# A change to a kernel

A Trainium2 kernel in raw Bass. Each change is traced through the code before it is run; then its result is given, and at the end why.

## The inputs

From the reference program:

~~~python
D_MODEL = 2048
BATCH = 1
SEQ = 256
DEPTH = 1
HEAD_DIM = 128
N_MIX_HEADS = D_MODEL // HEAD_DIM
A_HEADS = N_MIX_HEADS // 4
B_HEADS = (N_MIX_HEADS - A_HEADS) // 2
C_HEADS = N_MIX_HEADS - A_HEADS - B_HEADS
A_DK = HEAD_DIM
A_DV = HEAD_DIM
A_W = A_HEADS * A_DK
B_W = B_HEADS * HEAD_DIM
C_W = C_HEADS * HEAD_DIM
MIX_W = A_W + B_W + C_W
IN_SPLITS = [A_W, A_W, A_W, A_W, B_W, B_W, B_W, B_HEADS, C_W, C_W, C_W]
IN_COLS = sum(IN_SPLITS)
A_CHUNK = 64
B_Q_BLOCK = 128
C_BLOCK = 256
C_TOPK = 3
C_Q_BLOCK = 64
D_FF = 5632
CONV_W = 3
PLE_DIM = 256
EPS = 1e-6
TINY = 1e-30
NEG = -1e30
MIX_WIDTH = D_MODEL
BLOCK = 128
SWA_HEADS = 16
SWA_KV_HEADS = 2
SWA_HEAD_DIM = 64
SWA_GROUP = SWA_HEADS // SWA_KV_HEADS
WINDOW = 128
REL_BUCKETS = 32
REL_MAX_DIST = 128
MLA_HEADS = 8
MLA_Q_RANK = 384
MLA_KV_RANK = 128
MLA_NOPE_DIM = 128
MLA_ROPE_DIM = 64
MLA_V_DIM = 128
MLA_QK_DIM = MLA_NOPE_DIM + MLA_ROPE_DIM
ROPE_THETA = 10000.0
D_FF_2 = 4 * D_MODEL
OFF_SWA_Q = 0
def setup_inputs(seed=0):
    out = dict(first_inputs(seed))
    for name, value in second_inputs(seed + 1).items():
        if name != "x":
            out[name + "_2"] = value
    return out
def setup_inputs(seed=0):
    import zlib
    import numpy as np
    out = dict(_drawn_inputs(seed))
    spreads = {}
    factors = {'attn_norm': 3.946,
     'fox_bf': 4.395,
     'hgrn_onorm': 8.0,
     'fox_qnorm': 8.0,
     'fox_knorm': 8.0,
     'moba_qnorm': 8.0,
     'moba_knorm': 8.0,
     'ffn_norm': 4.233,
     'conv_b': 8.0,
     'ple_norm': 64.0,
     'b_mod_2': 5.096,
     'attn_norm_g_2': 8.0,
     'swa_sinks_2': 200.0,
     'rel_bias_2': 12.301,
     'mla_q_norm_g_2': 31.587,
     'mla_kv_norm_g_2': 38.469,
     'mlp_norm_g_2': 22.836,
     'final_norm_g_2': 21.845}
    for name, (base, spread) in spreads.items():
        noise = np.random.default_rng([zlib.crc32(name.encode()), seed]).standard_normal(out[name].shape)
        drawn = base * np.exp(spread * noise) if base else spread * noise
        out[name] = __import__('jax').numpy.asarray(drawn.astype(out[name].dtype))
    for name, factor in factors.items():
        out[name] = (out[name] * factor).astype(out[name].dtype)
    return out
~~~

## The kernel

This version passes the check below. Parts that the changes do not touch are left out, as marked.

~~~python
from contextlib import ExitStack
import numpy as np
import concourse.bass as bass
from concourse import mybir
F32 = mybir.dt.float32
F32R = mybir.dt.float32r
ACT = mybir.ActivationFunctionType
ALU = mybir.AluOpType
AX = mybir.AxisListType
P = 128
T = 256
DM = 2048
KB = DM // P
# ... lines 14 to 17 left out
A_H, B_H, C_H = 4, 6, 6
D_FF = 5632
D_FF2 = 8192
SWA_H, SWA_D, SWA_KV = 16, 64, 2
MLA_H, MLA_N, MLA_R = 8, 128, 64
MLA_QR, MLA_KVR = 384, 128
REL = 32
# ... lines 25 to 27 left out
CH = 8
# ... lines 29 to 35 left out
U_IN2 = 16
U_UQ, U_UKV = 3, 2
U_FFN2 = 2 * D_FF2 // P
UNITS = U_A + U_B + U_C + 2 * U_OUT + U_FFN1 + U_PLEP + U_PLEG + U_IN2 + U_UQ + U_UKV + 2 * U_OUT + U_FFN2
RAW = 4
HS = 4
LOOK = 3
NMOD = 2 * 6 * KB
MOD_SLOTS = 2
COLS = {}
# ... lines 46 to 61 left out
        before = dict(self.n)
# ... lines 63 to 83 left out
def build(nc, a):
    ctx = ExitStack()
    with ctx:
        base = [16512]
        def at(name, shape, off_kb, dt=F32):
            return nc.alloc_sbuf_tensor_at(name, shape, dt, offset=base[0] + int(off_kb * 1024))
        def sem(name):
            return ctx.enter_context(nc.semaphore(name))
        raw = at("raw", [P, RAW, 2048], 0)
        wh = at("wh", [P, HS, 1024], 32, F32R)
# ... lines 94 to 100 stand in the diff
        xc = at("xc", [P, KB // 2, 2, T], 128, F32R)
# ... lines 102 to 104 left out
        gsig = at("gsig", [P, A_H, T], 128)
# ... lines 106 to 112 stand in the diff
        dist = at("dist", [P, T], 182)
# ... lines 114 to 123 left out
        T0 = 187.5
# ... lines 125 to 141 left out
        vt = at("vt", [P, 2, 8 * P], T0 + 9)
        gtmp = at("gtmp", [B_H, T], T0 + 17)
# ... lines 144 to 157 stand in the diff
        hs2 = [at("hs2a", [P, CH, 2, T], 64, F32R), at("hs2b", [P, CH, 2, T], 128, F32R)]
        rstd_b = at("rstd_b", [P, T + 2], 146)
# ... lines 160 to 164 left out
        PS = [ctx.enter_context(nc.psum_tensor(f"ps{i}", [P, 512], F32)) for i in range(8)]
        rel_dram = nc.dram_tensor("rel_rows", [SWA_H, 384], F32, kind="Internal").ap()
        c_dram = nc.dram_tensor("c_silu", [KB, P], F32, kind="Internal").ap()
        s_raw = [sem(f"raw_loaded{i}") for i in range(RAW)]
        s_round, s_split, s_used, s_evac = map(sem, ("hi_rounded", "lo_ready", "half_used", "block_taken"))
        s_modl = [sem(f"mod_loaded{i}") for i in range(MOD_SLOTS)]
        s_modu, s_mod = sem("mod_used"), sem("mod_ready")
        s_dch = sem("dve_chain")
        s_par, s_p, s_c, s_hm, s_cs, s_cact = map(sem, (
            "params_loaded", "p_loaded", "c_loaded", "hmask_loaded", "cossin_loaded", "c_exp_ready"))
        s_crow, s_cw, s_cb = map(sem, ("c_silu_ready", "c_silu_written", "c_spread"))
        s_x = [sem(f"x_loaded{g}") for g in range(4)]
        s_w0, s_const = sem("first_half_loaded"), sem("constants_loaded")
# ... lines 178 to 183 stand in the diff
        s_ha, s_hv, s_hp = map(sem, ("hgrn_act", "hgrn_dve", "hgrn_pe"))
        s_hsq, s_hss, s_hrms, s_hr, s_hb, s_hn, s_qk = map(sem, (
            "head_squares", "head_square_sums", "head_rms", "head_rstd", "head_rstd_spread",
            "head_normed", "qk_ready"))
        s_vT, s_vt, s_fa, s_fv = map(sem, ("v_transposed", "v_tokens", "gate_act", "gate_dve"))
        s_sc, s_lg, s_nm, s_ex, s_pr, s_tr, s_pt, s_pv, s_oe = map(sem, (
            "scores_ready", "scores_taken", "neg_max_ready", "exp_ready", "probs_ready",
            "probs_transposed", "probsT_copied", "pv_ready", "out_taken"))
        s_rl, s_rp, s_rr, s_rw, s_rb = map(sem, (
            "rel_loaded", "rel_rows_psum", "rel_rows_sbuf", "rel_rows_written", "bias_loaded"))
        s_pm, s_kvr = map(sem, ("rope_swapped", "rope_done"))
# ... lines 195 to 198 left out
        cols = lambda name: par[:, COLS[name][0]:COLS[name][0] + COLS[name][1]]
        col = lambda name, k=0: par[:, COLS[name][0] + k:COLS[name][0] + k + 1]
        SH1, SC1, G1, SH2, SC2, G2 = (mod[:, KB * i:KB * (i + 1)] for i in range(6))
        GAIN = {**{n: cols(n) for n in ("attn", "ffn", "ple")}, "attn2": gmod[:, 0:KB], "mlp2": gmod[:, KB:2 * KB]}
        FIRST = {}
        u0 = b0 = 0
        for name, nu, nb in (("A", U_A, 16), ("B", U_B, 19), ("C", U_C, 18), ("out", U_OUT, 16), ("outb", U_OUT, 16),
                             ("ffn1", U_FFN1 - KB // 4, 2 * (D_FF // P) + KB * NC1), ("plep", U_PLEP, 8),
                             ("down1", KB // 4, KB), ("pleg", U_PLEG, 16),
                             ("in2", U_IN2, 16), ("uq", U_UQ, 6), ("ukv", U_UKV, 8),
                             ("out2", U_OUT, 16), ("out2b", U_OUT, 16), ("ffn2", U_FFN2, NC2 * (CH + KB))):
# ... lines 210 to 214 left out
        J_FOX, J_MOBA, J_SWA, J_MLA = 0, B_H, B_H + C_H, B_H + C_H + SWA_H
        J_END = J_MLA + MLA_H
        N_ATTN, N_FFN, N_PLE, N_ATTN2, N_MLP2, N_FINAL = range(6)
# ... lines 218 to 224 stand in the diff
        def gemm_blocks(kind, h):
            if kind == "full":
# ... lines 227 to 233 left out
        XPAIR = [xs[:, k, :, :] for k in range(KB)]
        XFFN = XPAIR[0:8] + [xc[:, k, :, :] for k in range(8)]
# ... lines 236 to 242 stand in the diff
        SCALED["in2"] = SCALED["pleg"] + U_PLEG
        SCALED["ffn2"] = SCALED["in2"] + U_IN2
        hpairs = lambda buf, n=CH: [buf[:, j, :, :] for j in range(n)]
        MOD_UNIT = 5
        JOB_LAG = 3
# ... lines 248 to 267 stand in the diff
        spread = lambda j, n: ident[0:n, j:j + 1].to_broadcast([n, P])
        part = lambda t: slice(P * t, P * (2 * t + 1))
        keys = lambda t: P * (t + 1)
        def fox_job(h):
            sel = ident[0:B_H, h:h + 1]
            return dict(scores=lambda t: [(sec[:, S0 + h, qt(t)], sec[:, S0 + B_H + h, 0:keys(t)]),
                                          (fnp[:, 0, qt(t)], sel.to_broadcast([B_H, keys(t)])),
                                          (sel.to_broadcast([B_H, P]), fnp[:, 1, 0:keys(t)])],
                        bias=causal, scale=1.0, slope=None, sink=None,
                        v=[vt[:, q, h * P:(h + 1) * P] for q in range(2)], rows=slice(0, P), out=mix[:, A_H + h, :])
        def moba_job(h):
# ... lines 279 to 294 stand in the diff
        def mla_job(h):
            r = slice(MLA_R * (h % 2), MLA_R * (h % 2) + MLA_R)
            return dict(scores=lambda t: [(lat[:, QN + h, qt(t)], lat[:, KN + h, 0:keys(t)]),
                                          (lat[r, QR + h // 2, qt(t)], sec2[r, KR, 0:keys(t)])],
                        bias=causal, scale=(MLA_N + MLA_R) ** -0.5, slope=None, sink=None,
# ... lines 300 to 332 left out
        def _(pool):
            pool.dma_start(crow[:, :], a["c"]).then_inc(s_c, 16)
            pool.wait_ge(s_raw[1], 16)
            for n in range(MOD_SLOTS):
                pool.dma_start(modraw[:, n, :], a["wmod"][n, :, :]).then_inc(s_modl[n], 16)
# ... lines 338 to 341 left out
            with pool.Fori(0, POOL_MODS // MOD_SLOTS - 1) as i:
                for n in range(MOD_SLOTS):
                    pool.wait_ge(s_modu, i * MOD_SLOTS + n + 1)
# ... lines 345 to 365 stand in the diff
            def unit(kind, src, xwait=None, between=None, joined=False):
                for half in range(2):
                    if between:
                        between(half)
                    hh, b = c.n["h"], c.n["b"]
                    pe.wait_ge(s_split, c.val("h", hh + 1))
# ... lines 372 to 400 left out
            def early_sums(n, i, at):
                if i in at:
                    square_sums(n, at.index(i))
# ... lines 404 to 420 left out
            def v_transposes(n, v, g):
                if g >= 2:
                    pe.wait_ge(s_vt, n + g - 1)
                for q in range(2):
                    for t in range(2):
                        m = nc.tensor.transpose(PS[6 + g % 2][:, (2 * t + q) * P:(2 * t + q + 1) * P],
                                                v[:, 2 * g + q, qt(t)], ident[:, :])
                m.then_inc(s_vT, 1)
# ... lines 429 to 525 left out
            def eights(name, src, between, n):
                for u in range(U_OUT):
                    unit("eight", src[0:8], XS[name] if u == 0 else None, lambda q: between(2 * u + q))
                for u in range(U_OUT):
                    unit("eight", src[8:16], XS[name] + 8 if u == 0 else None,
                         lambda q: early_sums(n, 2 * u + q, SUM_EIGHT))
# ... lines 532 to 550 left out
            for _ in range(2 * U_PLEP):
# ... lines 552 to 563 left out
                m.then_inc(s_used, 1)
                c.n["h"] += 1
                c.n["b"] += 2
            pe.wait_ge(s_h, CH * NC1 + CH_LAST)
# ... lines 568 to 637 stand in the diff
                    job_step(J_MLA, mla_job, MLA_H, j)
            eights("mix2", XMIX["out2"], mla, N_MLP2)
            pe.wait_ge(s_sh, 4)
            ups(XD, name="mlp2", late_sums=N_MLP2, joined=True)
            ups(XD, joined=True)
            pe.wait_ge(s_xs, XS["mlp2n"] + KB)
# ... lines 644 to 654 left out
        def _(act):
# ... lines 656 to 682 left out
            def half_copy(tmps):
# ... lines 684 to 688 left out
                nc.scalar.activation(tmps[:, n % slots, :], PS[c.n["b"] % 4][:, T:2 * T], ACT.Copy).then_inc(s_hc, 1)
# ... lines 690 to 692 left out
            low_half_a = lambda: half_copy(tk_a)
# ... lines 694 to 704 stand in the diff
                nc.scalar.activation(sq[:, g % 2, :, :], x[:, 4 * g:4 * g + 4, :], ACT.Square).then_inc(s_sq, 1)
# ... lines 706 to 719 left out
            def shift_hi(n, shift):
                act.wait_ge(s_mod, n + 1)
                nc.scalar.activation(xd[:, :, 0, T:T + 2], shift.unsqueeze(2).to_broadcast([P, KB, 2]), ACT.Copy
                                     ).then_inc(s_sh, 1)
# ... lines 724 to 728 left out
            def his(phase, dsts, srcs):
                act.wait_ge(s_used, 2 * FIRST[phase][0])
                for d, s in zip(dsts, srcs):
                    nc.scalar.activation(d[:, 0, :], s, ACT.Copy).then_inc(s_yh, 1)
# ... lines 733 to 854 left out
            def moba(i):
# ... lines 856 to 858 left out
                for j in moba_steps(i):
# ... lines 860 to 867 stand in the diff
                his(phase, XMIX[phase][8:], [mix[:, k, :] for k in range(8, KB)])
                b = FIRST[phase][1] + KB
                def second(i):
                    if i:
                        act.wait_ge(s_evac, b + i)
                        hi_x(into_next, [i - 1])
                    early_squares(n, i, SQ_EIGHT, 4, lambda g: act.wait_ge(s_evac, b + 4 * g + 4))
# ... lines 875 to 960 left out
            def sigmoid(j):
                act.wait_ge(s_scl, SCALED["pleg"] + j + 1)
                nc.scalar.activation(yf[:, j % 2, :], yf[:, j % 2, :], ACT.Sigmoid).then_inc(s_ps, 1)
            c.n["b"] = FIRST["pleg"][1]
            def shifted(j):
                if j == 1:
                    act.wait_ge(s_used, 2 * FIRST["pleg"][0])
                    shift_hi(0, SH1)
# ... lines 969 to 977 stand in the diff
            sigmoid(U_PLEG - 1)
            for k in (KB - 2, KB - 1):
                act.wait_ge(s_pled, k + 1)
# ... lines 981 to 1029 stand in the diff
            def downs2(first):
                step(first)
                steps(KB // 2 - 1)
            def relu2(n):
                y, u = c.n["y"], up[:, n % 2, :]
                add_bias("ffn2", n, u, ACT.Relu)
                act.wait_ge(s_evac, FIRST["ffn2"][1] + n + 1)
# ... lines 1037 to 1042 stand in the diff
            def ffn2_body(first):
# ... lines 1044 to 1058 left out
        def _(dve):
            c = Counts(dve, h=0, b=0, c=0, m=0, g=0, y=0, l=0, t=0)
            def link(*ins):
                for i in ins:
                    i.then_inc(s_dch, 1)
                c.n["c"] += len(ins)
                dve.wait_ge(s_dch, c.val("c", c.n["c"]))
# ... lines 1066 to 1070 left out
            def half(before=None, after=None):
                if before:
                    dve.wait_ge(s_used, c.val("h", c.n["h"]))
                    before()
                sub(c.n["h"] + LOOK)
                if after:
                    after()
                c.n["h"] += 1
            def tail(before):
                dve.wait_ge(s_used, c.val("h", c.n["h"]))
                before()
# ... lines 1082 to 1113 left out
            def mods(n, where=None):
                dst = modp if where is None else modt
                for j in range(n):
                    m = c.n["m"]
                    v = 16 * (m // 2 + 1)
                    dve.wait_ge(s_modl[m % 2], v + c.i * (8 * c.per["m"]) if c.per else v)
                    o = m if where is None else where + j
                    nc.vector.tensor_tensor_reduce(out=modraw[:, m % 2, :], in0=modraw[:, m % 2, :],
                                                   in1=cb[:, (m % 2) * 1024:(m % 2 + 1) * 1024],
                                                   scale=1.0, scalar=0.0, op0=ALU.mult, op1=ALU.add,
                                                   accum_out=dst[:, o:o + 1]).then_inc(s_modu, 1)
                    c.n["m"] += 1
            def fulls(n, ev, nmod=lambda j: 0, between=lambda i: None, late=0):
                for j in range(n):
                    half((lambda: ev(j - 1)) if j > late else None, after=lambda: between(2 * j))
# ... lines 1129 to 1145 stand in the diff
                             after=lambda: (second(i) if part else between(i)))
                    tail(lambda: add_blocks([KB - 1], gate))
                lo_x(into_next, [KB - 1])
                square_adds(n, 3)
            def lo_x(name, ks):
                for k in ks:
                    dve.wait_ge(s_yh, XS[name] + k + 1)
# ... lines 1153 to 1155 left out
            def shift_lo(n, shift):
                dve.wait_ge(s_sh, 2 * n + 1)
                nc.vector.tensor_tensor(xd[:, :, 1, T:T + 2], shift.unsqueeze(2).to_broadcast([P, KB, 2]),
                                        xd[:, :, 0, T:T + 2].bitcast(F32), ALU.subtract).then_inc(s_sh, 1)
            def take_rstd(phase, j, by):
                if j >= 2:
                    dve.wait_ge(s_evac, FIRST[phase][1] + j - 1)
                nc.vector.tensor_tensor(tb[:, j % 2, :], bank()[:, 0:T + 2], by[:, :], ALU.mult).then_inc(s_scl, 1)
            def lo(ready, pair, src, shift=None):
                dve.wait_ge(s_yh, ready + 1)
                hi = pair[:, 0, :].bitcast(F32)
                if shift is None:
                    m = nc.vector.tensor_tensor(pair[:, 1, :], src, hi, ALU.subtract)
                else:
                    m = nc.vector.scalar_tensor_tensor(pair[:, 1, :], src, shift, hi, ALU.add, ALU.subtract)
                m.then_inc(s_xs, 1)
# ... lines 1172 to 1187 left out
                    nc.vector.scalar_tensor_tensor(yn[:, k % 4, :], x[:, k, :], GAIN["mlp2"][:, k:k + 1], rstd[:, 0:T],
                                                   ALU.mult, ALU.mult).then_inc(s_yn, 1)
# ... lines 1190 to 1211 left out
                            m = nc.vector.scalar_tensor_tensor(prob[:, J % 3, part(t)], s, d["scale"], b, ALU.mult, ALU.add)
# ... lines 1213 to 1485 left out
            def mod_parts(n0, n1):
                part = modp[:, 2 * n0 * KB:2 * n1 * KB].rearrange("p (n a) -> p n a", a=2)
                m = mod[:, n0 * KB:n1 * KB]
                link(nc.vector.tensor_tensor(m, part[:, :, 0], part[:, :, 1], ALU.add))
                link(nc.vector.tensor_tensor(m, m, cols("bmod")[:, n0 * KB:n1 * KB], ALU.add))
            def gained(n, scale, weight):
                g = gmod[:, n * KB:(n + 1) * KB]
# ... lines 1493 to 1500 stand in the diff
                    square_adds(N_PLE, 3)
# ... lines 1502 to 1507 stand in the diff
                if j >= 4:
# ... lines 1509 to 1521 left out
            def swa(i):
                if i == 1:
                    square_adds(N_ATTN2, 3)
# ... lines 1525 to 1573 stand in the diff
                take(up[:, j % 2, :])
                dve.wait_ge(s_evac, c.val("b", c.n["b"]))
# ... lines 1576 to 1582 left out
            def first_half(n):
# ... lines 1584 to 1586 left out
                if n == 3:
                    h_lo(hs2[0], 0)
# ... lines 1589 to 1594 stand in the diff
            for n in range(2 * CH):
                half((lambda: relu_in(n - 1)) if n > 2 else None, after=lambda: first_half(n))
# ... lines 1597 to 1613 left out
def kernel(**inputs):
# ... lines 1615 to 1620 left out
    def tiles(m):
        k, n = m.shape
        return m.reshape(k // P, P, n // P, P).transpose(2, 1, 0, 3)
    w = np.zeros((UNITS, P, 2, 8, P), f32)
    at = [0]
    def put(t, per_half):
        b, _, k, _ = t.shape
        if per_half == 0:
            w[at[0]:at[0] + b] = t.reshape(b, P, 2, 8, P)
            at[0] += b
        else:
            t = t.reshape(b // (2 * per_half), 2, per_half, P, k, P).transpose(0, 3, 1, 2, 4, 5)
            n = t.shape[0]
            w[at[0]:at[0] + n, :, :, 0:per_half * k] = t.reshape(n, P, 2, per_half * k, P)
            at[0] += n
# ... lines 1636 to 1645 left out
    gate, up, down = (i[k][0] for k in ("w_gate", "w_up", "w_down"))
# ... lines 1647 to 1654 left out
    put(tiles(i["w_ple_gate"][0]), 0)
    w2 = i["w_in_2"][0]
# ... lines 1657 to 1669 stand in the diff
    for c in range(NC2 + 2):
# ... lines 1671 to 1701 left out
    oneh = (np.arange(REL + 1)[:, None] == bucket[None, :]).astype(f32)
    rel = np.concatenate([i["rel_bias_2"], np.full((1, SWA_H), NEG, f32)], axis=0)
    half = MLA_R // 2
# ... lines 1705 to 1707 left out
    cossin = np.stack([np.cos(ang), sign * np.sin(ang)], axis=1).astype(f32)
    swap = np.where(np.arange(P) % MLA_R < half, np.arange(P) + half, np.arange(P) - half)
    perm = (np.arange(P)[:, None] == swap[None, :]).astype(f32)
# ... lines 1711 to 1728 left out
~~~

## The check

Each version is built for the chip and then run in the instruction-level simulator with its race detector on. The run must end, and the outputs must be finite and agree with the reference within bounds. A version can fail by a data race, a semaphore race, a deadlock, NaN or inf, wrong values, a read of memory that it has not written, or a refusal by the build. The simulator fills memory that was never written with NaN and refuses most reads of bytes that still belong to an earlier tile.

## Change 1, to the kernel above

~~~diff
--- before.py
+++ after.py
@@ -94,7 +94,7 @@
         wl = at("wl", [P, HS, 1024], 48, F32R)
         modraw = at("modraw", [P, MOD_SLOTS, 1024], 64)
         cb = at("cb", [P, 2048], 72)
-        tbias = at("tbias", [P, SWA_H, T], 64)
+        tbias = at("tbias", [P, SWA_H, T], 112)
         x = at("x", [P, KB, T], 80)
         xs = at("xs", [P, KB, 2, T], 96, F32R)
         mix = at("mix", [P, KB, T], 128)
@@ -106,7 +106,8 @@
         sec = at("sec", [P, 37, T], 144)
         xd = at("xd", [P, KB, 2, T + 2], 148, F32R)
         sec2 = at("sec2", [P, 16, T], 96)
-        lat = at("lat", [P, 20, T], 148)
+        lat = at("lat", [P, 28, T], 148)
+        xlat = at("xlat", [P, 4, 2, T], 136, F32R)
         S0, S1 = 0, 19
         ident = at("ident", [P, P], 181)
         ones = at("ones", [P, P], 181.5)
@@ -144,14 +145,14 @@
         fnp = at("fnp", [B_H, 2, T], T0 + 18)
         hsq = at("hsq", [P, 2, 512], T0)
         hrs = at("hrs", [2 * B_H, T], T0 + 4)
-        hsq4 = at("hsq4", [P, 4, T], T0)
-        hvr = at("hvr", [P, 2, T], T0 + 4)
+        hsq4 = at("hsq4", [P, 4, T], 136)
+        hvr = at("hvr", [P, 2, T], 142)
         cossin = at("cossin", [P, 2, T], T0 + 17)
         perm = at("perm", [P, P], T0 + 19)
         rtmp = at("rtmp", [P, 2, T], T0 + 3)
-        relb = at("relb", [REL + 1, SWA_H], T0)
-        oneh = at("oneh", [REL + 1, 384], T0 + 8.5)
-        rrow = at("rrow", [SWA_H, 384], T0 + 10)
+        relb = at("relb", [REL + 1, SWA_H], 180.5)
+        oneh = at("oneh", [REL + 1, 384], T0 + 12)
+        rrow = at("rrow", [SWA_H, 384], T0 + 13.5)
         up = at("up", [P, 2, T], 144)
         yf = at("yf", [P, 2, T], 146)
         hs = at("hs", [P, CH, 2, T], 148, F32R)
@@ -178,6 +179,7 @@
         s_hc, s_scl, s_tap = sem("low_half_copied"), sem("block_scaled"), sem("last_tap_ready")
         s_ones = sem("ones_ready")
         s_sh = sem("shift_split")
+        s_ch, s_cl = sem("latent_hi_ready"), sem("latent_pair_ready")
         s_sq, s_sqh, s_sqs, s_ssq, s_rms, s_yn, s_yh, s_xs = map(sem, (
             "squares_ready", "squares_halved", "squares_added", "square_sums", "rms_ready", "normed",
             "x_hi_ready", "x_pair_ready"))
@@ -218,7 +220,7 @@
         XS = {}
         n = 0
         for name, k in (("attn", 16), ("mix", 16), ("ffn", 16), ("p", 2), ("ple", 16), ("attn2", 16),
-                        ("cq", 4), ("mix2", 16), ("mlp2", 16), ("mlp2n", 16)):
+                        ("mix2", 16), ("mlp2", 16), ("mlp2n", 16)):
             XS[name] = n
             n += k
         RSTD = {n: rstd_a if n == N_ATTN else rstd_b if n == N_ATTN2 else rstd for n in range(6)}
@@ -236,7 +238,7 @@
         XP = [px[:, k, :, :] for k in range(2)]
         XD = [xd[:, k, :, :] for k in range(KB)]
         XOF = {"attn": XPAIR, "ffn": XFFN, "ple": XPAIR, "attn2": XD, "mlp2": XD}
-        XLAT = XPAIR[8:12]
+        XLAT = [xlat[:, k, :, :] for k in range(4)]
         XMIX = {"out": XPAIR, "out2": XPAIR[8:16] + XPAIR[0:8]}
         SCALED = {"B": U_A, "C": U_A + U_B, "out": U_A + U_B + U_C,
                   "pleg": U_A + U_B + U_C + 2 * (D_FF // P)}
@@ -248,20 +250,20 @@
         LEVELS = LVL + [128]
         FOX_V, FOX_J, MOBA_N = 8, 13, 2 * U_C - 8
         MOBA_J = 1
-        REL_AT, LAT, SWA_J = 7, 12, 20
-        IN2_HALVES = 2 * (U_IN2 + U_UQ + U_UKV)
-        MLA_J = 5
+        REL_AT, VT_AT, LAT, SWA_EARLY, SWA_J = 24, 8, 21, 6, 10
+        MLA_J = 2
         SQ_EIGHT, SQ_QUAD, SQ_PLE = 5, 3, 10
         SUM_EIGHT, SUM_QUAD, SUM_PLE = (9, 13), (7,), (14, 22, 30)
         def share(n, i, first, end):
             i, m = i - first, end - first
             return range(n * i // m, n * (i + 1) // m) if 0 <= i < m else ()
         normed_in = lambda u: share(KB, u, 3, 14)
-        IN2_MODS = 14
-        POOL_MODS = (NMOD - IN2_MODS + 1) // 2 * 2
+        LATE_MODS = 14
+        POOL_MODS = NMOD - LATE_MODS
         fox_steps = lambda i: share(B_H + JOB_LAG, i, FOX_J, MOBA_N)
         moba_steps = lambda i: share(C_H + JOB_LAG, i, MOBA_J, 2 * U_OUT)
-        swa_steps = lambda i: share(SWA_H + JOB_LAG, i, SWA_J, IN2_HALVES)
+        SWA_STEP = [SWA_J + 2 * s if s < SWA_EARLY else LAT + 2 + s - SWA_EARLY for s in range(SWA_H + JOB_LAG)]
+        swa_steps = lambda i: [s for s, at_half in enumerate(SWA_STEP) if at_half == i]
         mla_steps = lambda i: share(MLA_H + JOB_LAG, i, MLA_J, 2 * U_OUT)
         qt = lambda t: slice(t * P, (t + 1) * P)
         into = lambda j, n: strip[:, 2 * B_H - 1 - j:2 * B_H - 1 - j + n]
@@ -279,16 +281,18 @@
             return dict(scores=lambda t: [(sec[:, S1 + h, qt(t)], sec[:, S1 + C_H + h, 0:keys(t)])],
                         bias=dist, scale=None, slope=SLOPES[h], sink=None,
                         v=[vt[:, q, h * P:(h + 1) * P] for q in range(2)], rows=slice(0, P), out=mix[:, A_H + B_H + h, :])
-        CQ, CKV, KR, SWA_K, SWA_V, SWA_Q = 0, 3, 4, 5, 7, 8
-        QN, QR, KN = 0, 8, 12
-        _dst = [lat[:, q:q + 2, :] for q in range(0, KN + MLA_H, 2)] + [mix[:, 8 + q:10 + q, :] for q in range(0, MLA_H, 2)]
+        SWA_V, SWA_K, SWA_Q, CQ, CKV, KR = 0, 1, (3, 4, 5, 10, 11, 12, 13, 14), 6, 9, 15
+        QN, QR, KN, VN = 0, 8, 12, 20
         LATENT_BANKS = [1] * (2 * U_UQ) + [2] * (2 * U_UKV)
+        _dst = [lat[:, o + q:o + q + 2, :].rearrange("p a t -> p (a t)")
+                for o, n in ((QR, 4), (QN, 8), (VN, 8), (KN, 8)) for q in range(0, n, 2)]
         LATENT_DST = [_dst[sum(LATENT_BANKS[:n]):sum(LATENT_BANKS[:n + 1])] for n in range(len(LATENT_BANKS))]
-        ROPE = [lat[:, QR + q, :] for q in range(4)] + [sec2[:, KR, :]]
+        ROPE = [sec2[:, KR, :]] + [lat[:, QR + q, :] for q in range(4)]
+        ROPE_AT = 2
         def swa_job(h):
             r = slice(SWA_D * (h % 2), SWA_D * (h % 2) + SWA_D)
             kv = h // (SWA_H // SWA_KV)
-            return dict(scores=lambda t: [(sec2[r, SWA_Q + h // 2, qt(t)], sec2[r, SWA_K + kv, 0:keys(t)])],
+            return dict(scores=lambda t: [(sec2[r, SWA_Q[h // 2], qt(t)], sec2[r, SWA_K + kv, 0:keys(t)])],
                         bias=tbias[:, h, ::-1], scale=SWA_D ** -0.5, slope=None, sink=col("sink", h),
                         v=[vt[:, 0, q * P + kv * SWA_D:q * P + (kv + 1) * SWA_D] for q in range(2)],
                         rows=r, out=mix[r, h // 2, :])
@@ -345,21 +349,25 @@
                     pool.dma_start(modraw[:, n:n + 1, :],
                                    a["wmod"][bass.ds(i * MOD_SLOTS + (MOD_SLOTS + n), 1), :, :]
                                    .rearrange("a p n -> p a n")).then_inc(s_modl[n], 16)
-            pool.wait_ge(s_sqs, 4 * N_ATTN2 + 4)
+            def mod_loads(m0, m1):
+                for m in range(m0, m1):
+                    pool.wait_ge(s_modu, m - MOD_SLOTS + 1)
+                    pool.dma_start(modraw[:, m % MOD_SLOTS, :], a["wmod"][m, :, :]).then_inc(s_modl[m % MOD_SLOTS], 16)
+            pool.wait_ge(s_xs, XS["p"] + 2)
             pool.dma_start(relb[:, :], a["rel"]).then_inc(s_rl, 16)
             pool.dma_start(oneh[:, :], a["oneh"]).then_inc(s_rl, 16)
-            for m in range(POOL_MODS, NMOD):
-                pool.wait_ge(s_modu, m - MOD_SLOTS + 1)
-                pool.dma_start(modraw[:, m % MOD_SLOTS, :], a["wmod"][m, :, :]).then_inc(s_modl[m % MOD_SLOTS], 16)
+            mod_loads(POOL_MODS, POOL_MODS + MOD_SLOTS)
             pool.wait_ge(s_rr, 1)
             pool.dma_start(rel_dram, rrow[:, :]).then_inc(s_rw, 16)
             pool.wait_ge(s_rw, 16)
-            pool.wait_ge(s_modu, NMOD)
+            pool.wait_ge(s_used, 2 * FIRST["in2"][0])
             for g in range(4):
                 src = bass.AP(tensor=rel_dram.tensor, offset=g * 4 * 384, ap=[[1, P], [384, 4], [1, T]])
                 pool.dma_start(tbias[:, 4 * g:4 * g + 4, :], src).then_inc(s_rb, 16)
+            pool.wait_ge(s_ssq, 4 * N_ATTN2 + 4)
             pool.dma_start(cossin[:, :, :], a["cossin"]).then_inc(s_cs, 16)
             pool.dma_start(perm[:, :], a["perm"]).then_inc(s_cs, 16)
+            mod_loads(POOL_MODS + MOD_SLOTS, NMOD)
         @block.tensor
         def _(pe):
             c = Counts(pe, h=0, b=0, hp=0)
@@ -568,70 +576,78 @@
             c.n["hp"] += CH_LAST
             for u in range(KB // 4):
                 unit("quad", hpairs(hs, CH_LAST), between=lambda q: early_sums(N_PLE, 2 * u + q, SUM_QUAD))
+            def pleg(i):
+                early_sums(N_ATTN2, i, SUM_PLE)
+                if i == REL_AT:
+                    pe.wait_ge(s_rl, 32)
+                    nc.tensor.matmul(PS[5][0:SWA_H, 0:384], relb[:, :], oneh[:, :], start=True, stop=True).then_inc(s_rp, 1)
             for u in range(U_PLEG):
-                unit("full", XPAIR, XS["ple"] if u == 0 else None, lambda q: early_sums(N_ATTN2, 2 * u + q, SUM_PLE))
+                unit("full", XPAIR, XS["ple"] if u == 0 else None, lambda q: pleg(2 * u + q))
                 for g in ((1, 2), (3,))[u] if u < 2 else ():
                     square_sums(N_PLE, g)
             def swa(i):
                 if i == 4:
                     square_sums(N_ATTN2, 3)
-                if i == REL_AT:
-                    pe.wait_ge(s_rl, 32)
-                    pe.wait_ge(s_rms, N_ATTN2 + 1)
-                    nc.tensor.matmul(PS[4][0:SWA_H, 0:384], relb[:, :], oneh[:, :], start=True, stop=True).then_inc(s_rp, 1)
-                if i == LAT + 2:
+                if i == VT_AT:
                     pe.wait_ge(s_rr, 1)
-                    pe.wait_ge(s_hsq, 13)
-                    for k in range(3):
-                        m = nc.tensor.matmul(PS[4][:, 0:T], ones[:, :], hsq4[:, k, :], start=k == 0, stop=k == 2)
-                    m.then_inc(s_hss, 1)
-                    nc.tensor.matmul(PS[5][:, 0:T], ones[:, :], hsq4[:, 3, :], start=True, stop=True).then_inc(s_hss, 1)
-                if i == SWA_J - 2:
                     pe.wait_ge(s_evac, FIRST["in2"][1] + SWA_V + 1)
                     for t in range(2):
                         m = nc.tensor.transpose(PS[7][:, qt(t)], sec2[:, SWA_V, qt(t)], ident[:, :])
                     m.then_inc(s_vT, 1)
+                if i == LAT + 1:
+                    pe.wait_ge(s_hsq, 13)
+                    pe.wait_ge(s_oe, J_SWA + SWA_EARLY - JOB_LAG)
+                    for k in range(3):
+                        m = nc.tensor.matmul(PS[7][:, 0:T], ones[:, :], hsq4[:, k, :], start=k == 0, stop=k == 2)
+                    m.then_inc(s_hss, 1)
+                    nc.tensor.matmul(PS[7][:, T:2 * T], ones[:, :], hsq4[:, 3, :], start=True, stop=True).then_inc(s_hss, 1)
                 for j in swa_steps(i):
                     if j == 0:
                         pe.wait_ge(s_vt, 7)
+                    if j == SWA_EARLY:
                         pe.wait_ge(s_hrms, 4)
                     if j % 2 == 0 and j < SWA_H:
-                        pe.wait_ge(s_evac, FIRST["in2"][1] + SWA_Q + j // 2 + 1)
+                        pe.wait_ge(s_evac, FIRST["in2"][1] + SWA_Q[j // 2] + 1)
                     job_step(J_SWA, swa_job, SWA_H, j)
             pe.wait_ge(s_sh, 2)
             for u in range(U_IN2):
                 unit("full", XD, XS["attn2"] if u == 0 else None, lambda q: swa(2 * u + q), True)
-            pe.wait_ge(s_xs, XS["cq"] + 4)
+            pe.wait_ge(s_cl, 3)
             for n in range(2 * (U_UQ + U_UKV)):
                 swa(2 * U_IN2 + n)
-                hh, b = c.n["h"], c.n["b"]
+                r = n - ROPE_AT
+                if 0 <= r < len(ROPE):
+                    if r == 0:
+                        pe.wait_ge(s_cs, 32)
+                        pe.wait_ge(s_lg, J_MLA)
+                    if r >= 2:
+                        pe.wait_ge(s_kvr, r - 1)
+                    pe.wait_ge(s_evac, FIRST["uq"][1] + (r + 1) // 2)
+                    nc.tensor.matmul(PS[4 + r % 2][:, 0:T], perm[:, :], ROPE[r], start=True, stop=True).then_inc(s_pm, 1)
+                if n == 2 * U_UQ:
+                    pe.wait_ge(s_cl, 4)
+                hh, b, nb = c.n["h"], c.n["b"], LATENT_BANKS[n]
                 pe.wait_ge(s_split, hh + 1)
                 src = XLAT[0:3] if n < 2 * U_UQ else XLAT[3:4]
-                for q in range(LATENT_BANKS[n]):
-                    pe.wait_ge(s_evac, b + q - 3)
+                for q in range(nb):
+                    pe.wait_ge(s_evac, b - 3 if nb == 1 else b - 2)
                     for r in range(2):
                         out = PS[(b + q) % 4][:, r * T:(r + 1) * T]
                         for k, pair in enumerate(src):
-                            w = slice(((2 * q + r) * len(src) + k) * P, ((2 * q + r) * len(src) + k + 1) * P)
-                            hi, lo = wh[:, hh % HS, w], wl[:, hh % HS, w]
+                            t = (2 * q + r) * len(src) + k
+                            hi, lo = wh[:, hh % HS, t * P:(t + 1) * P], wl[:, hh % HS, t * P:(t + 1) * P]
                             nc.tensor.matmul(out, hi, pair[:, 0, :], start=k == 0, stop=False)
                             nc.tensor.matmul(out, hi, pair[:, 1, :], start=False, stop=False)
                             m = nc.tensor.matmul(out, lo, pair[:, 0, :], start=False, stop=k == len(src) - 1)
                 m.then_inc(s_used, 1)
                 c.n["h"] += 1
-                c.n["b"] += LATENT_BANKS[n]
+                c.n["b"] += nb
             def mla(i):
                 if i == 0:
-                    pe.wait_ge(s_cs, 32)
                     pe.wait_ge(s_evac, FIRST["out2"][1])
                     pe.wait_ge(s_oe, J_MLA)
-                if i < len(ROPE):
-                    if i >= 2:
-                        pe.wait_ge(s_kvr, i - 1)
-                    nc.tensor.matmul(PS[4 + i % 2][:, 0:T], perm[:, :], ROPE[i],
-                                     start=True, stop=True).then_inc(s_pm, 1)
                 if i < MLA_H // 2:
-                    v_transposes(7, mix[:, 8:16, :], i)
+                    v_transposes(7, lat[:, VN:VN + MLA_H, :], i)
                 for j in mla_steps(i):
                     if j == 0:
                         pe.wait_ge(s_kvr, len(ROPE))
@@ -694,11 +710,11 @@
             def steps(n):
                 for _ in range(n):
                     step()
-            def takes(b, dsts):
+            def latent_take(n):
+                b, q = FIRST["uq"][1] + sum(LATENT_BANKS[:n]), LATENT_BANKS[n] - 1
                 act.wait_ge(s_used, c.n["h"])
                 act.wait_ge(s_evac, b)
-                for n, dst in enumerate(dsts):
-                    nc.scalar.activation(dst.rearrange("p a t -> p (a t)"), PS[(b + n) % 4][:, :], ACT.Copy).then_inc(s_evac, 1)
+                nc.scalar.activation(LATENT_DST[n][q], PS[(b + q) % 4][:, :], ACT.Copy).then_inc(s_evac, 1)
             def squares(n, g):
                 if 4 * n + g >= 2:
                     act.wait_ge(s_sqs, 4 * n + g - 1)
@@ -860,8 +876,9 @@
                     job_step(J_MOBA, moba_job, C_H, j)
             low_half_a()
             def eights(phase, first_done, jobs_done, between, n, into_next, mixed, begin=None):
-                act.wait_ge(s_oe, first_done)
-                his(phase, XMIX[phase], [mix[:, k, :] for k in range(8)])
+                if first_done:
+                    act.wait_ge(s_oe, first_done)
+                    his(phase, XMIX[phase], [mix[:, k, :] for k in range(8)])
                 for u in range(U_OUT):
                     step(between=lambda q: between(2 * u + q))
                 act.wait_ge(s_oe, jobs_done)
@@ -969,9 +986,13 @@
                 for k in (0, 1) if j == 3 else (j - 2,) if j > 3 else ():
                     act.wait_ge(s_pled, k + 1)
                     hi_x("attn2", [k])
+            def rel_rows(i):
+                if i == REL_AT + 1:
+                    act.wait_ge(s_rp, 1)
+                    nc.scalar.activation(rrow[:, :], PS[5][0:SWA_H, 0:384], ACT.Copy).then_inc(s_rr, 1)
             for j in range(U_PLEG):
                 step((lambda: sigmoid(j - 1)) if j > 2 else (lambda: root(N_PLE)) if j == 2 else None,
-                     lambda q: ((shifted(j) if q else None),
+                     lambda q: ((shifted(j) if q else None), rel_rows(2 * j + q),
                                 early_squares(N_ATTN2, 2 * j + q, SQ_PLE, 8, lambda g: act.wait_ge(s_pled, 4 * g + 4))),
                      low_half if j else None, (lambda: (sigmoid(0), sigmoid(1))) if j == 2 else None)
             low_half()
@@ -981,49 +1002,44 @@
                 hi_x("attn2", [k])
             in2_bias = lambda j: add_bias("in2", j, sec2[:, j, :])
             def swa(i):
-                if i == REL_AT:
-                    act.wait_ge(s_rp, 1)
-                    nc.scalar.activation(rrow[:, :], PS[4][0:SWA_H, 0:384], ACT.Copy).then_inc(s_rr, 1)
+                if i == VT_AT + 1:
+                    act.wait_ge(s_vT, 7)
+                    nc.scalar.activation(vt[:, 0, 0:T], PS[7][:, 0:T], ACT.Copy).then_inc(s_vt, 1)
                 if i == LAT:
                     act.wait_ge(s_evac, FIRST["in2"][1] + CKV + 1)
-                    act.wait_ge(s_rr, 1)
                     nc.scalar.activation(hsq4[:, :, :], sec2[:, CQ:CQ + 4, :], ACT.Square).then_inc(s_hsq, 1)
-                if i == SWA_J - 1:
-                    act.wait_ge(s_rw, 16)
-                    act.wait_ge(s_vT, 7)
-                    nc.scalar.activation(vt[:, 0, 0:T], PS[7][:, 0:T], ACT.Copy).then_inc(s_vt, 1)
-                if i == LAT + 6:
-                    act.wait_ge(s_qk, 2)
-                    his("in2", XLAT, [sec2[:, CQ + k, :] for k in range(4)])
-                if i == LAT + 3:
-                    for j in range(2):
-                        act.wait_ge(s_hss, 12 + j + 1)
-                        nc.scalar.activation(hvr[:, j, :], PS[4 + j][:, 0:T], ACT.Sqrt, scale=1.0 / (MLA_QR, MLA_KVR)[j],
-                                             bias=col("eps")).then_inc(s_hrms, 1)
+                if i == LAT + 1:
+                    act.wait_ge(s_hss, 14)
+                    for k in range(2):
+                        nc.scalar.activation(hvr[:, k, :], PS[7][:, k * T:(k + 1) * T], ACT.Sqrt,
+                                             scale=1.0 / (MLA_QR, MLA_KVR)[k], bias=col("eps")).then_inc(s_hrms, 1)
+                for k in (0, 1, 2) if i == LAT + 5 else (3,) if i == LAT + 6 else ():
+                    act.wait_ge(s_qk, 2 + k // 3)
+                    nc.scalar.activation(XLAT[k][:, 0, :], sec2[:, CQ + k, :], ACT.Copy).then_inc(s_ch, 1)
                 for j in swa_steps(i):
-                    if j == 0:
-                        act.wait_ge(s_qk, 2)
                     job_step(J_SWA, swa_job, SWA_H, j)
+                    k, r = divmod(j - JOB_LAG, 2)
+                    if r and k >= 0:
+                        act.wait_ge(s_oe, J_SWA + 2 * k + 2)
+                        his("in2", XMIX["out2"][k:], [mix[:, k, :]])
             for u in range(U_IN2):
                 step((lambda: squares(N_ATTN2, 3), root_table, lambda: root(N_ATTN2))[u] if u < 3 else lambda: in2_bias(u - 1),
                      lambda q: swa(2 * u + q), late=(lambda: (in2_bias(0), in2_bias(1))) if u == 2 else None)
-            b = FIRST["uq"][1]
-            for n in range(len(LATENT_DST)):
+            for n in range(len(LATENT_BANKS)):
                 rnd(c.n["h"] + LOOK)
                 if n == 0:
                     in2_bias(U_IN2 - 1)
                 else:
-                    takes(b, LATENT_DST[n - 1])
-                    b += len(LATENT_DST[n - 1])
+                    latent_take(n - 1)
                 swa(2 * U_IN2 + n)
                 c.n["h"] += 1
-            takes(b, LATENT_DST[-1])
+            latent_take(len(LATENT_BANKS) - 1)
             def mla(i):
                 if i < MLA_H // 2:
                     v_copy(7, i)
                 for j in mla_steps(i):
                     job_step(J_MLA, mla_job, MLA_H, j)
-            eights("out2", J_MLA, J_END, mla, N_MLP2, "mlp2", "mix2", lambda: shift_hi(1, SH2))
+            eights("out2", None, J_END, mla, N_MLP2, "mlp2", "mix2", lambda: shift_hi(1, SH2))
             def ups2(buf, first=None):
                 for j in range(CH):
                     step((lambda: h_hi(buf, j - 1)) if j else first)
@@ -1037,6 +1053,7 @@
                 act.wait_ge(s_h, y - 1)
                 nc.scalar.activation(yf[:, y % 2, :], u, ACT.Square).then_inc(s_hy, 1)
                 h_hi(hs2[n // CH], n % CH)
+            act.wait_ge(s_modu, NMOD)
             for n in range(2 * CH):
                 step((lambda: root(N_MLP2)) if n == 2 else (lambda: relu2(n - 1)) if n > 2 else None,
                      late=(lambda: (relu2(0), relu2(1))) if n == 2 else lambda: hi_normed(normed_in(n)))
@@ -1129,17 +1146,18 @@
                     half((lambda: [ev(k) for k in range(late)]) if late and j == late else None,
                          after=lambda: (between(2 * j + 1), mods(nmod(j))))
                 tail(lambda: ev(n - 1))
-            def eights(phase, name, jobs_done, between, n, into_next, gate=None, begin=None):
+            def eights(phase, name, jobs_done, between, n, into_next, gate=None, begin=None, nmod=0, split=False):
                 def second(i):
                     if i == 1 and begin:
                         begin()
                     if i:
                         lo_x(into_next, [i - 1])
                     early_adds(n, i, SQ_EIGHT + 1, 4)
+                    mods(nmod * (i % 2))
                 for part in range(2):
                     if part:
                         dve.wait_ge(s_oe, jobs_done)
-                    for k in range(8 * part, 8 * part + 8):
+                    for k in range(8 if split else 8 * part, 8 * part + 8):
                         lo(XS[name] + k, XMIX[phase][k], mix[:, k, :])
                     for i in range(2 * U_OUT):
                         half((lambda: add_blocks([i - 1], gate)) if i else None,
@@ -1493,8 +1511,8 @@
                 link(nc.vector.tensor_scalar(g, scale, 1.0, None, ALU.add))
                 nc.vector.tensor_tensor(g, g, weight, ALU.mult).then_inc(s_mod, 1)
                 dve.wait_ge(s_mod, n + 1)
-            rest = NMOD - IN2_MODS - c.n["m"]
-            assert rest >= 0 and NMOD - IN2_MODS >= 4 * KB
+            rest = NMOD - LATE_MODS - c.n["m"]
+            assert rest >= 0 and NMOD - LATE_MODS >= 10 * KB
             def ple_first(j):
                 mods(len(share(rest, j, 0, U_PLEG)))
                 if j == 0:
@@ -1502,6 +1520,10 @@
                     dve.wait_ge(s_modu, 4 * KB)
                     mod_parts(0, 2)
                     gained(0, SC1, cols("attn2"))
+                if j == 1:
+                    dve.wait_ge(s_modu, 10 * KB)
+                    mod_parts(2, 5)
+                    gained(1, SC2, cols("mlp2"))
                 if j == 2:
                     shift_lo(0, SH1)
                     rms_ready(N_PLE)
@@ -1525,49 +1547,60 @@
                 if i == 4:
                     link(nc.vector.memset(rstd_b[:, T:T + 2], 1.0))
                     rms_ready(N_ATTN2)
-                if i == LAT + 3:
-                    mod_parts(2, 6)
-                    gained(1, SC2, cols("mlp2"))
-                if i == LAT + 4:
-                    dve.wait_ge(s_hrms, 4)
-                    link(nc.vector.reciprocal(hvr[:, :, :], hvr[:, :, :]))
-                if i == LAT + 7:
-                    for k in range(4):
-                        lo(XS["cq"] + k, XLAT[k], sec2[:, CQ + k, :])
-                if i == LAT + 5:
-                    for k in range(4):
-                        g = cols("kvn") if k == 3 else cols("qn")[:, k:k + 1]
-                        b = sec2[:, CQ + k, :]
-                        m = nc.vector.scalar_tensor_tensor(b, b, g, hvr[:, k // 3, :], ALU.mult, ALU.mult)
-                    m.then_inc(s_qk, 1)
-                    dve.wait_ge(s_qk, 2)
+                    dve.wait_ge(s_rw, 16)
+                for k in range(2):
+                    if i == LAT + 2 + k:
+                        dve.wait_ge(s_hrms, 3 + k)
+                        link(nc.vector.reciprocal(hvr[:, k, :], hvr[:, k, :]))
+                    if i == LAT + 4 + k:
+                        for j in (3,) if k else range(3):
+                            g = cols("kvn") if k else cols("qn")[:, j:j + 1]
+                            b = sec2[:, CQ + j, :]
+                            m = nc.vector.scalar_tensor_tensor(b, b, g, hvr[:, k, :], ALU.mult, ALU.mult)
+                        m.then_inc(s_qk, 1)
+                        dve.wait_ge(s_qk, 2 + k)
+                    if i == LAT + 6 + k:
+                        for j in (3,) if k else range(3):
+                            dve.wait_ge(s_ch, j + 1)
+                            nc.vector.tensor_tensor(XLAT[j][:, 1, :], sec2[:, CQ + j, :], XLAT[j][:, 0, :].bitcast(F32),
+                                                    ALU.subtract).then_inc(s_cl, 1)
+                for j in swa_steps(i - 1):
+                    k, r = divmod(j - JOB_LAG, 2)
+                    if r and k >= 0:
+                        lo(XS["mix2"] + k, XMIX["out2"][k], mix[:, k, :])
                 for j in swa_steps(i):
                     if j == 0:
                         dve.wait_ge(s_rb, 64)
                     job_step(J_SWA, swa_job, SWA_H, j)
-            fulls(U_IN2, lambda j: take_rstd("in2", j, rstd_b), lambda j: len(share(IN2_MODS, j, 0, 7)), swa, late=2)
-            for n in range(len(LATENT_DST)):
-                half(after=lambda: swa(2 * U_IN2 + n))
-                c.n["b"] += len(LATENT_DST[n])
-            def mla(i):
-                if i == 0:
-                    dve.wait_ge(s_cs, 32)
-                    dve.wait_ge(s_evac, FIRST["out2"][1])
-                if i < len(ROPE):
-                    dve.wait_ge(s_pm, i + 1)
-                    if i:
-                        dve.wait_ge(s_kvr, i)
-                    b = ROPE[i]
-                    m1 = nc.vector.tensor_tensor(rtmp[:, 0, :], PS[4 + i % 2][:, 0:T], cossin[:, 1, :], ALU.mult)
+            fulls(U_IN2, lambda j: take_rstd("in2", j, rstd_b), lambda j: 1 <= j <= 4, swa, late=2)
+            def latent_take(n):
+                if LATENT_BANKS[n] == 2:
+                    b = FIRST["uq"][1] + sum(LATENT_BANKS[:n])
+                    dve.wait_ge(s_evac, b)
+                    nc.vector.tensor_copy(LATENT_DST[n][0], PS[b % 4][:, :]).then_inc(s_evac, 1)
+            def rope(r):
+                if 0 <= r < len(ROPE):
+                    dve.wait_ge(s_pm, r + 1)
+                    if r == 0:
+                        dve.wait_ge(s_cs, 32)
+                    else:
+                        dve.wait_ge(s_kvr, r)
+                    b = ROPE[r]
+                    m1 = nc.vector.tensor_tensor(rtmp[:, 0, :], PS[4 + r % 2][:, 0:T], cossin[:, 1, :], ALU.mult)
                     link(m1, nc.vector.tensor_tensor(rtmp[:, 1, :], b, cossin[:, 0, :], ALU.mult))
                     nc.vector.tensor_tensor(b, rtmp[:, 0, :], rtmp[:, 1, :], ALU.add).then_inc(s_kvr, 1)
+            for n in range(len(LATENT_BANKS)):
+                half((lambda: latent_take(n - 1)) if n else None, after=lambda: (swa(2 * U_IN2 + n), rope(n - ROPE_AT)))
+                c.n["b"] += LATENT_BANKS[n]
+            tail(lambda: latent_take(len(LATENT_BANKS) - 1))
+            def mla(i):
                 for j in mla_steps(i):
                     if j == 0:
                         dve.wait_ge(s_kvr, len(ROPE))
                     job_step(J_MLA, mla_job, MLA_H, j)
             dve.wait_ge(s_oe, J_MLA)
             dve.wait_ge(s_evac, FIRST["out2"][1])
-            eights("out2", "mix2", J_END, mla, N_MLP2, "mlp2", G1, lambda: shift_lo(1, SH2))
+            eights("out2", "mix2", J_END, mla, N_MLP2, "mlp2", G1, lambda: shift_lo(1, SH2), 1, True)
             def relu2(j):
                 y = c.n["y"]
                 dve.wait_ge(s_hy, c.val("y", y - 1))
@@ -1589,6 +1622,11 @@
                     h_lo(hs2[0], 1)
                 normed(normed_in(n))
             def second_half(n):
+                if n < 2:
+                    mods(1)
+                if n == 2:
+                    dve.wait_ge(s_modu, NMOD)
+                    mod_parts(5, 6)
                 if n >= 3:
                     h_lo(hs2[(n - 1) // CH], (n - 1) % CH)
                 normed_lo(normed_in(n - 1))
@@ -1657,13 +1695,12 @@
     q, kv = SWA_H * SWA_D, SWA_D
     kr = q + 2 * SWA_KV * kv + MLA_QR + MLA_KVR
     lat = q + 2 * SWA_KV * kv
-    put(tiles(np.concatenate([w2[:, lat:kr], w2[:, kr:], w2[:, kr:]]
-                             + [w2[:, q + g * kv:q + (g + 1) * kv] for g in (0, 0, 1, 1)]
-                             + [w2[:, q + SWA_KV * kv:lat], w2[:, 0:q]], axis=1)), 0)
+    put(tiles(np.concatenate([w2[:, q + SWA_KV * kv:lat]] + [w2[:, q + g * kv:q + (g + 1) * kv] for g in (0, 0, 1, 1)]
+                             + [w2[:, 0:3 * P], w2[:, lat:kr], w2[:, 3 * P:q], w2[:, kr:], w2[:, kr:]], axis=1)), 0)
     uq = i["w_uq_2"][0].reshape(MLA_QR, MLA_H, MLA_N + MLA_R)
-    put(tiles(np.concatenate([uq[:, :, :MLA_N].reshape(MLA_QR, -1), uq[:, :, MLA_N:].reshape(MLA_QR, -1)], axis=1)), 2)
+    put(tiles(np.concatenate([uq[:, :, MLA_N:].reshape(MLA_QR, -1), uq[:, :, :MLA_N].reshape(MLA_QR, -1)], axis=1)), 2)
     ukv = i["w_ukv_2"][0].reshape(MLA_KVR, MLA_H, MLA_N + HD)
-    put(tiles(np.concatenate([ukv[:, :, :MLA_N].reshape(MLA_KVR, -1), ukv[:, :, MLA_N:].reshape(MLA_KVR, -1)], axis=1)), 4)
+    put(tiles(np.concatenate([ukv[:, :, MLA_N:].reshape(MLA_KVR, -1), ukv[:, :, :MLA_N].reshape(MLA_KVR, -1)], axis=1)), 4)
     for k in (0, KB // 2):
         put(tiles(i["w_out_2"][0])[:, :, k:k + KB // 2, :], 1)
     ff1, ff2 = i["w_ff1_2"][0], i["w_ff2_2"][0]
~~~

### Trace

1. The hunks in order.
   - `tbias` moves from 64 to 112. `lat` grows to 28 KiB and `xlat` is new at 136.
   - `hsq4` and `hvr` move to 136 and 142. `relb`, `oneh` and `rrow` move to 180.5, T0+12 and T0+13.5.
   - Semaphores `s_ch` and `s_cl` are added, and `cq` leaves `XS`.
   - `REL_AT`, `VT_AT`, `LAT`, `SWA_STEP`, `MLA_J` and `LATE_MODS` set a new schedule.
   - The `sec2` and `lat` slots are reordered, and the host column order follows.
   - Pool: new order of loads, with `mod_loads`.
   - PE: the rel matmul moves into pleg on PS[5], the latent sums go to PS[7], and rope moves into the latent loop.
   - ACT: `latent_take`, early `his` of mix, and `act.wait_ge(s_modu, NMOD)` before the ff1 loop.
   - DVE: mods in in2, eights and `second_half`, `mod_parts(2, 5)` in pleg and `mod_parts(5, 6)` in `second_half`.

2. Is `tbias` overwritten while it is still read? It spans 112..128, one KiB per head. `XMIX["out2"][k]` is XPAIR[8+k], at 112+2k..114+2k, which is exactly heads 2k and 2k+1. ACT writes it after `act.wait_ge(s_oe, J_SWA + 2 * k + 2)`, when both heads are out. The load into 112..128 waits `s_used >= 2 * FIRST["in2"][0]`, the end of pleg's reads of XPAIR. Both ends are guarded.

3. The 136..144 area. `hsq4` covers 136..140, `hvr` 142..144, and `XLAT[k]` 136+2k..138+2k.
   - The hi parts of XLAT[0..2] wait `s_qk >= 2`. That follows `s_hrms`, which follows `s_hss`, so PE has finished reading `hsq4`.
   - XLAT[3] lies on `hvr` and waits `s_qk >= 3`, after the last product that uses it.
   - The lo parts wait `s_ch >= j + 1`, and PE waits `s_cl` 3 and then 4.
   - SWA writes mix rows 0..7, at 128..136, below this area.
   These uses are ordered.

4. Is `lat` (148..176) written over live `xd`? The first `latent_take(0)` waits `s_used` of a finished uq half. The Trainium skill's TensorE page says matmuls complete in program order, so all in2 reads of `xd` are over by then.

5. The SWA schedule. Steps 0..5 fall at i = 10, 12, ..., 20; step 6 is at 23 and step 18 at 35, and there are 42 halves.
   - Step 0 needs block 3, which ACT takes at u = 4 (i = 8).
   - Step 6 needs block 10, taken at u = 11 (i = 22) before PE's i = 23.
   - Step 14 (i = 31) needs block 14, taken at i = 30.
   - `hsq4` at i = 21 needs block 9, taken at i = 20.
   No cycle shows here.

6. The `s_xs` and `s_yh` counts. `cq` is gone from `XS`, and its old `his`/`lo` increments now go to `s_ch`/`s_cl`. mix2 gets k = 0..7 from `swa` and 8..15 from `eights`, which with `split` loops from 8 in both parts: `range(8, 8)` is empty, then `range(8, 16)`. That makes 16 each.

7. Rope now runs at n = 2..6, with the last two SWA steps at i = 34 and 35. `rtmp` stays at T0+3..T0+5. Could it touch a job's probability buffers? Their addresses are in left-out lines, so this stays open.

8. The mods. `LATE_MODS = 14` and NMOD = 192, so m = 178..191 are late. in2 takes one each at j = 1..4 (`mods(True)` is one trip), giving 4. `eights` takes `nmod * (i % 2)` in its second part: eight odd values of i in 16 halves, giving 8. `second_half` takes one each at n = 0 and n = 1, giving 2. The total is 14. Thus `s_modu` reaches 192 only after DVE has run `second_half(1)` in the ff1 loop.
   Pool: m = 180 waits `s_modu >= 179`, met by DVE at j = 1, after `s_ssq >= 16`, which PE gives from i = 4. DVE needs m = 180 at j = 3, so this does not lock.

9. `ple_first(1)` waits `s_modu >= 160`, and DVE itself must already have issued 160 mods. The count before pleg comes from left-out lines, and the new assert only compares 178 with 160. This stays open.

10. ACT in the ff1 loop. The new line `act.wait_ge(s_modu, NMOD)` stands before `for n in range(2 * CH): step(...)`. Its purpose is visible: `hs2[0]` at 64..80 overlays `modraw` at 64..72, and `relu2` writes it through `h_hi`. What must happen before the wait is met? Let H be the first ff1 half.
    - ACT rounds weights LOOK = 3 halves ahead. The latent loop shows the rule: `rnd(c.n["h"] + LOOK)`, then `c.n["h"] += 1`. At the end of out2 it has done halves up to H+2.
    - Half H+3 is rounded only inside the first `step` of the loop, behind the new wait.

11. DVE at that point. `half` runs `sub(c.n["h"] + LOOK)` and only then `after()`. In half H it calls `sub(H+3)`. The body of `sub` is left out, but it makes the low part in `wl`, which is raw minus the rounded hi part, so it needs ACT's rounding of half H+3; the names `hi_rounded` and `lo_ready` say the same. DVE therefore stops in half H, before `first_half(0)`. `second_half(0)` belongs to half H+1 and `second_half(1)` to half H+3, whose `sub` needs half H+6.
    At this point DVE has issued 178 + 4 + 8 = 190 mods, so `s_modu` can be at most 190, short of 192.

12. Can something break the cycle? ACT could have satisfied DVE only by rounding through H+6 before the loop. The three-ahead rule forbids it. `s_modu` is incremented only by DVE's `mods`, and Pool only waits on it. PE can work through H+2 at most and then waits `s_split`, which DVE does not give. Moving `second_half` into a `before` call would not help, since `sub(H+3)` still precedes it in the DVE queue. The Trainium skill's TensorE page gives ScalarE and VectorE strict FIFO queues, so neither engine can pass its blocked instruction.

13. The remaining places. `mod_parts(5, 6)` at n = 2 comes after that stall. The host column orders match the slots: V, K, K, q0..q2, cq, ckv, q3..q7, kr; uq puts rope columns first and ukv puts V first, as in `_dst`. `relb` and `oneh` give a 33-partition fp32 matmul with 384 columns, within one bank.

14. Weighing. The certain fault is the cycle of steps 10 to 12: ACT waits for 192 mods, DVE can issue only 190 until ACT rounds the next weight half, and ACT cannot round until its wait ends. It holds on every schedule. Step 9 would be another hang, and step 7 would be a race met earlier, but both depend on left-out lines. The forecast is a deadlock at the start of the second feed-forward.

Verdict before the run: it deadlocks (chance of passing: 5 in 100).

### Result

The version deadlocked.

~~~text
DeadlockException: Deadlock detected!
simulate(): machine quiescent with 50 timeline(s) still parked — deadlock:
  core 0 I-13346: parked on SemWait { wait: SyncWait { sync_type: semaphore, id: 110, ant_name: Some("mod_used"), wait_mode: sem_ge_imm, wait_value: Some(192), wait_reg: None }, receive_overhead_ns: 4 }
  core 0 I-18019: parked on SemWait { wait: SyncWait { sync_type: semaphore, id: 104, ant_name: Some("hi_rounded"), wait_mode: sem_ge_imm, wait_value: Some(516), wait_reg: None }, receive_overhead_ns: 7 }
  core 0 I-19523: parked on SemWait { wait: SyncWait { sync_type: semaphore, id: 96, ant_name: Some("barrier_Pool_Activation_PE_DVE_SP_gather"), wait_mode: sem_ge_imm, wait_value: Some(4), wait_reg: None }, receive_overhead_ns: 8 }
  core 0 I-19527: parked on SemWait { wait: SyncWait { sync_type: semaphore, id: 105, ant_name: Some("lo_ready"), wait_mode: sem_ge_reg, wait_value: None, wait_reg: Some("SP_tmp_156") }, receive_overhead_ns: 0 }
[cut]
~~~

## Trying a fix

Steps 10 to 12 found this. The ACT wait on mod_used for 192 is the added line before the ff1 loop; the wait on hi_rounded for 516 is likely DVE's `sub`. The message is cut. The wait belongs just before `relu2(0)`, the first write into `hs2[0]`.

~~~diff
--- before.py
+++ after.py
@@ -1054,8 +1054,7 @@
                 nc.scalar.activation(yf[:, y % 2, :], u, ACT.Square).then_inc(s_hy, 1)
                 h_hi(hs2[n // CH], n % CH)
-            act.wait_ge(s_modu, NMOD)
             for n in range(2 * CH):
                 step((lambda: root(N_MLP2)) if n == 2 else (lambda: relu2(n - 1)) if n > 2 else None,
-                     late=(lambda: (relu2(0), relu2(1))) if n == 2 else lambda: hi_normed(normed_in(n)))
+                     late=(lambda: (act.wait_ge(s_modu, NMOD), relu2(0), relu2(1))) if n == 2 else lambda: hi_normed(normed_in(n)))
             def ffn2_body(first):
                 downs2(first)
~~~

Steps n = 0 and 1 of ACT round halves H+3 to H+6, all that DVE needs to reach `second_half(1)` and count 192. ACT then waits in step 2, still ahead of its first write over `modraw` and `cb`. The remaining risks are a left-out wait in `first_half` or `step`, and a fault behind the deadlock, such as a race over `rtmp` or a late use of `modp`. A pass is likely. Chance of passing: 85 in 100.

The patched version passed the check.

The patched version passes, which confirms that the program ends, with right values and no reported race in the simulator; it was not run on a chip. It cures the cycle: DVE can reach 192, and ACT still waits before `hs2[0]` is written. It gives up no part of the change. The wait could also stand just before `h_hi` in `relu2(0)`. That the `hi_rounded` wait sits in `sub` remains a guess at left-out lines.

## Why change 1 failed

The deciding rule comes from the code's order, with the Trainium skill's TensorE page giving ScalarE and VectorE strict FIFO queues: a wait must not stand ahead of work that its own increments need. Before the change DVE issued all 14 late mods inside in2, and Pool waited for `s_modu` at NMOD before it loaded `tbias` at 64, so the area was free of `modraw` before ff1. A chip would hang too.

The trace in hindsight. Steps 10 to 12 decided it, and the message and the patched version's pass bear them out.

Step 9 is false in "the new assert only compares 178 with 160": the line also tests `rest >= 0`. Its open hang did not occur, since the failing run reached the second feed-forward, and the patched version keeps those lines. Step 7's doubt about `rtmp` is settled for the simulator by the patched version's pass, not for a chip.

Step 11 rested on the left-out body of `sub` and on the left-out call of `second_half`, and step 8 on the left-out U_OUT, though the 16 blocks added one per half support its 16 halves.

To carry over. When a wait is added, or the increments it needs are moved, check that all the work of the waiting engine that those increments need stands ahead of the wait. Place the wait after that work and before the first access that it guards.
